# A change to a kernel

A Trainium2 kernel in Tile for eight cores. Each change is traced through the code before it is run; then its result is given, and at the end why.

## The inputs

From the reference program:

~~~python
D_MODEL = 1024
BATCH = 1
SEQ = 2048
DEPTH = 1
CHUNK = 64
RWKV_HEADS = 16
RWKV_HEAD_DIM = 64
RWKV_WIDTH = RWKV_HEADS * RWKV_HEAD_DIM
DECAY_LORA = 64
ICLR_LORA = 64
S5_GROUPS = 32
S5_GROUP_DIM = 16
S5_WIDTH = S5_GROUPS * S5_GROUP_DIM
S5_STATE = 64
SHIFT_WIDTH = 3 * RWKV_WIDTH + DECAY_LORA + ICLR_LORA
IN_WIDTH = SHIFT_WIDTH + RWKV_WIDTH + 2 * S5_WIDTH + 2 * D_MODEL
SPLIT_POINTS = (SHIFT_WIDTH,
                SHIFT_WIDTH + RWKV_WIDTH,
                SHIFT_WIDTH + RWKV_WIDTH + S5_WIDTH,
                SHIFT_WIDTH + RWKV_WIDTH + 2 * S5_WIDTH,
                SHIFT_WIDTH + RWKV_WIDTH + 2 * S5_WIDTH + D_MODEL)
RWKV_SPLITS = (RWKV_WIDTH, 2 * RWKV_WIDTH, 3 * RWKV_WIDTH, 3 * RWKV_WIDTH + DECAY_LORA)
RMS_EPS = 1e-6
LNX_EPS = 64e-5
DT_MIN = 1e-3
DT_MAX = 1e-1
kernel_name = 'rwkv7_s5_gated_hybrid_block'
_first_inputs = setup_float32
_narrow_inputs = setup_float32
~~~

The reference program's inputs, by name, type and shape, before any split over the cores:

~~~text
x: bfloat16 [1, 2048, 1024]
norm_g: bfloat16 [1, 1024]
w_in: bfloat16 [1, 1024, 7296]
mu_shift: bfloat16 [1, 3200]
w0: bfloat16 [1, 1024]
w_up: bfloat16 [1, 64, 1024]
a0: bfloat16 [1, 1024]
a_up: bfloat16 [1, 64, 1024]
k_k: bfloat16 [1, 1024]
k_a: bfloat16 [1, 1024]
r_k: bfloat16 [1, 16, 64]
lnx_g: bfloat16 [1, 1024]
lnx_b: bfloat16 [1, 1024]
lam_re: bfloat16 [1, 32, 64]
lam_im: bfloat16 [1, 32, 64]
log_dt: bfloat16 [1, 32]
b_re: bfloat16 [1, 32, 64, 16]
b_im: bfloat16 [1, 32, 64, 16]
c_re: bfloat16 [1, 32, 16, 64]
c_im: bfloat16 [1, 32, 16, 64]
d_skip: bfloat16 [1, 32, 16]
w_glu: bfloat16 [1, 512, 1024]
b_glu: bfloat16 [1, 1024]
p_a: bfloat16 [1, 1024, 1024]
p_b: bfloat16 [1, 512, 1024]
w_out: bfloat16 [1, 1024, 1024]
final_g: bfloat16 [1024]
~~~

## The kernel

This version passes the check below. Parts that the changes do not touch are left out, as marked.

~~~python
import math
import numpy as np
import ml_dtypes
from concourse import mybir
import concourse.bass as bass
BF = mybir.dt.bfloat16
F32 = mybir.dt.float32
I32 = mybir.dt.int32
A = mybir.AluOpType
AF = mybir.ActivationFunctionType
W8 = ("core_a", "core_b", "hbm")
GROUP = [list(range(8))]
CDEC = math.exp(-0.5)
def input_shard_spec():
    return {
        "w0": (None, W8), "a0": (None, W8), "k_k": (None, W8), "k_a": (None, W8),
        "r_k": (None, W8, None), "lnx_g": (None, W8), "lnx_b": (None, W8),
        "w_up": (None, None, W8), "a_up": (None, None, W8),
        "lam_re": (None, W8, None), "lam_im": (None, W8, None), "log_dt": (None, W8),
        "b_re": (None, W8, None, None), "b_im": (None, W8, None, None),
        "c_re": (None, W8, None, None), "c_im": (None, W8, None, None),
        "d_skip": (None, W8, None),
    }
def _consts():
# ... lines 25 to 27 left out
    def add(name, a):
        nonlocal pos
        a = np.asarray(a, np.float32)
        cols[name] = (pos, pos + a.shape[1])
        parts.append(a)
        pos += a.shape[1]
# ... lines 34 to 36 left out
    def two(m):
        return np.concatenate([m, m], 0)
# ... lines 39 to 55 left out
    add("J9", np.tile(np.arange(9.0), (128, 1)))
    return cols, np.concatenate(parts, 1).astype(ml_dtypes.bfloat16)
def kernel(tc, ins, outs):
    nc = tc.nc
    out = outs[0]
    V, S, G, T, SY = nc.vector, nc.scalar, nc.gpsimd, nc.tensor, nc.sync
    from contextlib import ExitStack
    st = ExitStack()
    with st:
        cp = st.enter_context(tc.sbuf_pool(name="cp", bufs=1))
        wk = st.enter_context(tc.sbuf_pool(name="wk", bufs=2))
        ps = st.enter_context(tc.psum_pool(name="ps", bufs=1))
        pid = nc.partition_id()
        def mm_ps(name, shape=(128, 512), dt=F32):
            return ps.tile(list(shape), dt, name=name, tag="mm", bufs=2)
        def ym_ps(name, shape=(128, 512), dt=F32):
            return ps.tile(list(shape), dt, name=name, tag="ym", bufs=1)
        def wk_ps(name, shape=(128, 8, 64), dt=F32):
            return ps.tile(list(shape), dt, name=name, tag="wkp", bufs=1)
        def tl_ps(name, shape=(128, 512), dt=F32):
            return ps.tile(list(shape), dt, name=name, tag="ym", bufs=1)
        nhalf = cp.tile([128, 16], F32, name="nhalf")
        G.memset(nhalf[:], -0.5)
        ones64 = cp.tile([128, 64], F32, name="ones64")
        G.memset(ones64[:], 1.0)
        cols, cdata = _consts()
        cdram = nc.inline_tensor(cdata, name="kconst")
        ct = cp.tile([128, cdata.shape[1]], BF, name="ct")
        x = ins["x"]
        w_in = ins["w_in"][0]
        xo = wk.tile([128, 2, 1024], BF, name="xo", tag="gt", bufs=1)
        gcol = cp.tile([128, 8], BF, name="gcol")
        for hf in range(2):
            for bb in range(2):
                (SY if bb == 0 else S).dma_start(out=xo[64 * bb:64 * bb + 64, hf, :], in_=x[0, bass.ds(pid * 64 + 1024 * hf + 512 * bb, 64), :])
            if hf == 0:
                S.dma_start(out=ct[:], in_=cdram[:, :])
                SY.dma_start(out=gcol[:], in_=ins["norm_g"][0].rearrange("(k p) -> p k", p=128))
        def C(n):
            a, b_ = cols[n]
            return ct[:, a:b_]
        names = ["mu_r", "mu_k", "mu_v", "mu_x", "w0", "a0", "k_k", "k_a", "r_k", "lnx_g", "lnx_b"]
        NP = len(names)
        pbf = cp.tile([128, NP], BF, name="pbf")
        mu = ins["mu_shift"][0]
        wp = {}
        def load_w(n, src):
            wp[n] = cp.tile([128, 8, 128], BF, name=f"w_{n}")
            SY.dma_start(out=wp[n][:], in_=src.rearrange("(k p) c -> p k c", p=128))
        def load_p(n):
            src = ins[n][0]
            if n == "r_k":
                src = src.rearrange("h n -> (h n)")
            i = names.index(n)
            SY.dma_start(out=pbf[:, i:i + 1], in_=src.unsqueeze(1))
        def load_pw(n, base):
            load_w(n, w_in[:, bass.ds(pid * 128 + base, 128)])
        wup = cp.tile([128, 128], BF, name="wup")
        aup = cp.tile([128, 128], BF, name="aup")
# ... lines 115 to 117 left out
        SY.dma_start(out=pbf[:, 0:3], in_=mu[0:3072].rearrange("(i c) -> c i", i=3)[bass.ds(pid * 128, 128), :])
        SY.dma_start(out=pbf[:, 3:4], in_=mu[3072:3200].unsqueeze(1))
        load_pw("k", 1024)
        SY.dma_start(out=wup[0:64, :], in_=ins["w_up"][0])
        SY.dma_start(out=aup[64:128, :], in_=ins["a_up"][0])
# ... lines 123 to 129 left out
        wp["u"] = cp.tile([128, 8, 128], BF, name="w_u")
        SY.dma_start(out=wp["u"][:, :, 0:64], in_=w_in[:, bass.ds(pid * 64 + 4224, 64)].rearrange("(k p) c -> p k c", p=128))
        G.tensor_copy(wp["u"][:, :, 64:128], wp["u"][:, :, 0:64])
        pf = cp.tile([128, NP], F32, name="pf")
# ... lines 134 to 136 left out
        def P(n):
            i = names.index(n)
            return pf[:, i:i + 1]
        bonesR = cp.tile([128, 128], BF, name="bonesR")
        V.tensor_scalar(bonesR[:], C("bones"), P("r_k"), 1.0, op0=A.mult, op1=A.mult)
        pd = cp.tile([128, 8], F32, name="pd")
        V.tensor_scalar(pd[:, 0:4], pf[:, 0:4], -1.0, 1.0, op0=A.mult, op1=A.add)
        V.tensor_scalar(pd[:, 4:6], pf[:, 4:6], 0.5, 0.0, op0=A.mult, op1=A.add)
        V.tensor_scalar(pd[:, 6:7], P("k_a"), 0.5, 0.0, op0=A.mult, op1=A.add)
        V.tensor_scalar(pd[:, 7:8], P("k_a"), -0.5, 1.0, op0=A.mult, op1=A.add)
        def s5_setup():
            sp = st.enter_context(tc.sbuf_pool(name="s5", bufs=1))
            sc = sp
            scr = wk.tile([128, 2056], F32, name="scr", tag="gt", bufs=1)
            used = [1028]
            def tl(n, shape, dt=F32):
                if n in ("tab", "rho", "xl"):
                    return sp.tile(shape, dt, name=n)
                sz = int(np.prod(shape[1:]))
                w = sz if dt != BF else (sz + 1) // 2
                o = used[0]
                used[0] += w
                assert used[0] <= 2056, (n, used[0])
                v = scr[0:shape[0], o:o + w]
                if dt != F32:
                    v = v.bitcast(dt)[:, 0:sz]
                dims = shape[1:]
                if len(dims) == 2:
                    v = v.rearrange("p (a b) -> p a b", a=dims[0])
                elif len(dims) == 3:
                    v = v.rearrange("p (a b c) -> p a b c", a=dims[0], b=dims[1])
                return v
            lr = tl("lr", [128, 4], BF)
            li = tl("li", [128, 4], BF)
# ... lines 171 to 173 left out
            for h in range(2):
                sl = slice(64 * h, 64 * h + 64)
                SY.dma_start(out=lr[sl], in_=ins["lam_re"][0].rearrange("g p -> p g"))
                SY.dma_start(out=li[sl], in_=ins["lam_im"][0].rearrange("g p -> p g"))
                a, b_ = ("b_re", "b_im") if h == 0 else ("b_im", "b_re")
                SY.dma_start(out=br[sl, 0], in_=ins[a][0].rearrange("g p h -> p g h"))
                SY.dma_start(out=br[sl, 1], in_=ins[b_][0].rearrange("g p h -> p g h"))
                a, b_ = ("c_re", "c_im") if h == 0 else ("c_im", "c_re")
                SY.dma_start(out=cr[:, 0, sl], in_=ins[a][0].rearrange("g h p -> (g h) p"))
                SY.dma_start(out=cr[:, 1, sl], in_=ins[b_][0].rearrange("g h p -> (g h) p"))
            SY.dma_start(out=ld[:], in_=ins["log_dt"][0].partition_broadcast(128))
            dsk = tl("dsk", [128, 4], BF)
# ... lines 186 to 195 left out
            J = C("J9").unsqueeze(1).to_broadcast([128, 4, 9])
# ... lines 197 to 203 left out
            def sincos(ph, ki, r):
                V.tensor_scalar(ki, ph, 1 / (2 * math.pi), 0.0, op0=A.mult, op1=A.add)
                V.scalar_tensor_tensor(out=r, in0=ki, scalar=-2 * math.pi, in1=ph, op0=A.mult, op1=A.add)
                V.tensor_scalar(r, r, -3.1415925, 3.1415925, op0=A.max, op1=A.min)
# ... lines 208 to 213 left out
            io = wk.tile([128, 257], I32, name="io", tag="s5x", bufs=1)
            G.iota(io[:], pattern=[[1, 257]], base=0, channel_multiplier=0)
            iof = wk.tile([128, 257], F32, name="iof", tag="ma", bufs=1)
# ... lines 217 to 250 left out
            Y = tl("Y", [128, 2, 4, 16])
# ... lines 252 to 268 left out
            X = scr[:, 128:256].rearrange("p (a b c) -> p a b c", a=2, b=4)
# ... lines 270 to 273 left out
            def cmul(o, a, pa, b_, pb, n, shape, sgn):
                ta = wk.tile(shape, F32, name=n + "a", tag="s5f", bufs=2)
                tb = wk.tile(shape, F32, name=n + "b", tag="s5f", bufs=2)
                G.tensor_tensor(ta[:], a, pa, op=A.mult)
                V.tensor_tensor(tb[:], b_, pb, op=A.mult)
                V.tensor_tensor(o, ta[:], tb[:], op=(A.add if sgn > 0 else A.subtract))
# ... lines 280 to 282 left out
            CA = sc.tile([128, 4, 16, 16], BF, name="CA")
# ... lines 284 to 286 left out
            M2 = sc.tile([128, 4, 8, 16], BF, name="M2")
            cmul(M2[:], X[:, 1].unsqueeze(2).to_broadcast(sh8), pw[:, 1, :, 1:9].unsqueeze(3).to_broadcast(sh8),
                 X[:, 0].unsqueeze(2).to_broadcast(sh8), pw[:, 0, :, 1:9].unsqueeze(3).to_broadcast(sh8), "m2", sh8, -1)
            Wa = wk.tile([128, 2, 4, 8, 16], BF, name="Wa", tag="e2", bufs=3)
# ... lines 291 to 297 left out
            Wr = wk.tile([128, 2, 4, 8, 16], BF, name="Wr", tag="e2", bufs=3)
            for l in range(8):
                G.tensor_copy(Wr[:, :, :, l, :], Wa[:, :, :, 7 - l, :])
            W = sc.tile([128, 2, 4, 128], BF, name="Wl")
# ... lines 302 to 306 left out
            Bp = wk.tile([128, 4, 15, 16], BF, name="Bp", tag="m2", bufs=2)
# ... lines 308 to 313 left out
            D = sc.tile([128, 4, 128], BF, name="Dm")
# ... lines 315 to 322 left out
            rho = sc.tile([128, 4], F32, name="rho")
            V.tensor_copy(rho[:], mag[:, :, 8])
            xl = sc.tile([128, 4, 1], F32, name="xl")
            return dict(xl=xl, CA=CA, M2=M2, W=W, D=D, rho=rho, tab=tab)
        s5 = {}
        def s5_half(hf, uT):
            if not s5:
                s5.update(s5_setup())
            us = nc.dram_tensor(f"us{hf}", [8, 16, 4, 128], BF)
            for g in range(4):
                SY.dma_start(out=us[:, :, g, :].rearrange("l h c -> h l c"), in_=uT[16 * g:16 * g + 16])
            uU = wk.tile([128, 4, 128], BF, name="uU", tag="uU", bufs=1)
# ... lines 335 to 340 left out
            ra = wk.tile([128, 4, 128], F32, name="ra", tag="s5f", bufs=2)
# ... lines 342 to 345 left out
            rb = wk.tile([128, 4, 128], F32, name="rb", tag="s5f", bufs=2)
            V.tensor_tensor(rb[:], w2[:], tab[:, 0, :, c0 + 1:c0 + 129], op=A.mult)
            V.tensor_tensor(ra[:], ra[:], rb[:], op=A.add)
            xs_ = wk.tile([128, 4, 129], F32, name="xs", tag="s5x", bufs=1)
# ... lines 350 to 353 left out
            for g in range(4):
                V.tensor_tensor_scan(out=xs_[:, g, 1:129], data0=s5["rho"][:, g:g + 1].to_broadcast([128, 128]),
                                     data1=ra[:, g], initial=xs_[:, g, 0:1], op0=A.mult, op1=A.add)
            s5["xs"] = s5["xl"]
            G.tensor_copy(s5["xl"][:], xs_[:, :, 128:129])
            xc = wk.tile([128, 2, 4, 128], BF, name="xc", tag="m2", bufs=2)
            G.tensor_tensor(xc[:, 0], xs_[:, :, 0:128], tab[:, 1, :, c0:c0 + 128], op=A.mult)
            G.tensor_tensor(xc[:, 1], xs_[:, :, 0:128], tab[:, 0, :, c0:c0 + 128], op=A.mult)
            yp = tl_ps("yp", (128, 4, 128))
            for g in range(4):
                T.matmul(yp[:, g], lhsT=s5["CA"][:, g, 8:16].rearrange("p l h -> p (l h)"), rhs=xc[:, 0, g], start=True, stop=False)
                T.matmul(yp[:, g], lhsT=s5["M2"][:, g].rearrange("p l h -> p (l h)"), rhs=xc[:, 1, g], start=False, stop=False)
                T.matmul(yp[:, g], lhsT=s5["D"][:, g], rhs=uU[:, g], start=False, stop=True)
            xh = wk.tile([128, 512], F32, name="xh", tag="s5f", bufs=2)
            ypf = yp[:].rearrange("p g c -> p (g c)")
            S.activation(xh[:], ypf, AF.Copy, scale=0.5)
            s_ = wk.tile([128, 512], F32, name="s_", tag="s5f", bufs=2)
            S.activation(s_[:], xh[:], AF.Square)
            V.tensor_scalar(s_[:], s_[:], 4 * 0.044715, 1.0, op0=A.mult, op1=A.add)
            V.tensor_tensor(s_[:], s_[:], xh[:], op=A.mult)
            S.activation(s_[:], s_[:], AF.Tanh, scale=2 * math.sqrt(2 / math.pi))
            yg = wk.tile([128, 4, 128], BF, name="yg", tag="uU", bufs=1)
            V.scalar_tensor_tensor(out=yg[:].rearrange("p g c -> p (g c)"), in0=s_[:], scalar=1.0, in1=xh[:], op0=A.add, op1=A.mult)
            ys = nc.dram_tensor(f"ys{hf}", [8, 16, 4, 128], BF)
            SY.dma_start(out=ys[:].rearrange("l h g c -> (l h) g c"), in_=yg[:])
            yT = wk.tile([128, 8, 128], BF, name="yT", tag="e2", bufs=3)
            for d in range(2):
                for g in range(4):
                    o = 64 * d + 16 * g
                    SY.dma_start(out=yT[o:o + 16], in_=ys[:, :, g, :].rearrange("l h c -> h l c"))
            yr = wk.tile([128, 8, 2, 64], BF, name="yr", tag="e2", bufs=3)
            for bb in range(2):
                G.tensor_copy(yr[:, :, bb, :].rearrange("p s (c l) -> p l s c", l=8),
                              yT[:, :, 64 * bb:64 * bb + 64].rearrange("p l (s c) -> p l s c", s=8))
            return yr
        def rsq_bcast(sq, scale, addv, floor, n, mm_ps=mm_ps):
            cpv = mm_ps(n + "c", (128, 8))
            for tt in range(4):
                T.matmul(cpv[:, 2 * tt:2 * tt + 2], lhsT=sq[:, 128 * tt:128 * tt + 128], rhs=C("hsel"), start=True, stop=True)
            rn = wk.tile([128, 8], F32, name=n + "rn", tag=n + "rn", bufs=2)
            if floor is not None:
                V.tensor_scalar(rn[:], cpv[:], floor, 0.0, op0=A.max, op1=A.add)
            else:
                V.tensor_scalar(rn[:], cpv[:], scale, addv, op0=A.mult, op1=A.add)
            G.tensor_tensor(rn[:], rn[:], nhalf[:, 0:8], op=A.pow)
            rb_ = wk.tile([128, 8, 64], BF, name=n + "rb", tag=n + "rsb", bufs=1)
            G.tensor_copy(rb_[:], rn[:].unsqueeze(2).to_broadcast([128, 8, 64]))
            bp = mm_ps(n + "b")
            rbf = rb_[:].rearrange("p a b -> p (a b)")
            for tt in range(4):
                T.matmul(bp[:, 128 * tt:128 * tt + 128], lhsT=rbf[:, 128 * tt:128 * tt + 128], rhs=C("ident"), start=True, stop=True)
            return bp
        TAGS = {"sk": ("t1", 3), "kr": ("t1", 3), "sq": ("t1", 3), "ysq": ("y", 3), "tg": ("t1", 3), "bb": ("t1", 3), "ic": ("ic", 1),
                "kh": ("kh", 1), "kk": ("kk", 1), "X0": ("X0", 2), "X": ("X", 4), "T": ("T", 2), "Z1": ("Z", 3),
# ... lines 408 to 410 left out
        def bt(n, shape=(128, 512), dt=BF, bufs=2):
            tag, bufs = TAGS.get(n, (n, 2))
            return wk.tile(list(shape), dt, name=n, tag=tag, bufs=bufs)
        HS = (slice(0, 64), slice(64, 128))
        state = dict(q={})
        hTs = []
        hs = cp.tile([128, 4, 8, 64], BF, name="hs")
        def own_hT():
            for hf in range(2):
                ss = wk.tile([128, 1], F32, name="ss", tag="ss", bufs=2)
                rs = wk.tile([128, 1], F32, name="rs", tag="rs", bufs=2)
                jk = wk.tile([128, 1024], BF, name="jk", tag="e2", bufs=3)
# ... lines 423 to 425 left out
                xs = wk.tile([128, 1024], BF, name="xsn", tag="e2", bufs=3)
# ... lines 427 to 433 left out
        def gather_h(b):
            hg = wk.tile([128, 8, 512], BF, name="hg", tag="hg", bufs=2)
            with tc.collective(replica_groups=GROUP, shared_outs=[hg[:]], sems=1) as cc:
                (recv,) = cc.sems
                inc = cc.remote_dma_broadcast_einops(hg[:], hs[:, b].rearrange("p k f -> p (k f)"), remote_sem=recv, repeat="R p f -> S p R f")
                cc.wait_inc(recv, inc, acquire=[hg[:]])
            hv = hg[:].rearrange("p r (k f) -> p k r f", k=8)
            return [hv[:, k] for k in range(8)]
        def proj(hT, n, N=512):
            p_ = mm_ps("p" + n, (128, N))
            for k in range(8):
                T.matmul(p_[:], lhsT=wp[n][:, k, :], rhs=hT[k], start=(k == 0), stop=(k == 7))
            return p_
        def block(b, hT, uT, ya):
            z = {}
            for i, n in enumerate(("x", "k", "r", "v")):
                mi = {"r": 0, "k": 1, "v": 2, "x": 3}[n]
                p_ = proj(hT, n)
                q = wk.tile([128, 513], BF, name="q" + n, tag="q", bufs=2)
                if b == 0:
                    G.memset(q[:, 0:1], 0.0)
                else:
                    G.tensor_copy(q[:, 0:1], state["q"][n][:])
                S.activation(q[:, 1:513], p_[:], AF.Copy, scale=pf[:, mi:mi + 1])
                cy = wk.tile([128, 1], BF, name="cy" + n, tag="cy" + n, bufs=2)
# ... lines 459 to 462 left out
            S.activation(z["x"][0:64], z["x"][0:64], AF.Tanh)
            pw_ = mm_ps("pw")
            T.matmul(pw_[:], lhsT=wup[:], rhs=z["x"][:], start=True, stop=True)
            thw = bt("thw", dt=F32)
            S.activation(thw[:], pw_[:], AF.Tanh, bias=pd[:, 4:5], scale=0.5)
            pa_ = mm_ps("pa")
            T.matmul(pa_[:], lhsT=aup[:], rhs=z["x"][:], start=True, stop=True)
            tha = bt("tha", dt=F32)
            S.activation(tha[:], pa_[:], AF.Tanh, bias=pd[:, 5:6], scale=0.5)
            cum = thw[:].rearrange("p (c t) -> p c t", c=8)
            for c in range(8):
                V.tensor_tensor_scan(out=cum[:, c, :], data0=ones64[:], data1=thw[:, 64 * c:64 * c + 64], initial=0.0, op0=A.add, op1=A.add)
            Pt = bt("Pt", (128, 8, 66))
            G.memset(Pt[:, :, 1:2], 1.0)
# ... lines 477 to 479 left out
            PC = bt("PC", (128, 8), F32)
            S.activation(PC[:], cum[:, :, 63], AF.Exp, scale=-CDEC / 2)
            dP = bt("dP", (128, 8, 64))
            G.tensor_tensor(dP[:], C("I2").unsqueeze(1).to_broadcast([128, 8, 64]), PC[:].unsqueeze(2).to_broadcast([128, 8, 64]), op=A.mult)
            gp = proj(hT, "ga")
            tg = bt("tg")
            S.activation(tg[:], gp[:], AF.Tanh, scale=0.5)
            gg = bt("gg")
            V.scalar_tensor_tensor(out=gg[:], in0=tg[:], scalar=1.0, in1=gp[:], op0=A.add, op1=A.mult)
            up = proj(hT, "u")
            o = uT[:, :, 64 * (b % 2):64 * (b % 2) + 64].rearrange("p l c -> p c l")
            S.activation(o, up[:].rearrange("p (c l) -> p c l", l=8), AF.Copy)
            ic = bt("ic")
            G.tensor_scalar(ic[:], tha[:], 0.5, 0.5, op0=A.mult, op1=A.add)
            sk = bt("sk")
            S.activation(sk[:], tha[:], AF.Identity, scale=pd[:, 6:7], bias=pd[:, 7:8])
# ... lines 496 to 505 left out
            AR = bt("AR", (128, 8, 128))
# ... lines 507 to 517 left out
            for n, src, rhs in (("Vc", v8(z["v"]), lambda h, c: C("C2")[HS[h], :]),
                                ("Kh", Kt[:], lambda h, c: dP[HS[h], c, :]),
                                ("Bh", Bt[:], lambda h, c: dP[HS[h], c, :]),
                                ("At", AR[:, :, 0:64], lambda h, c: C("nI2")[HS[h], :])):
                p_ = wk_ps(n + "p")
                for c in range(8):
                    for h in range(2):
                        T.matmul(p_[HS[h], c, :], lhsT=src[HS[h], c, :], rhs=rhs(h, c), start=True, stop=True)
                tm[n] = bt("t" + n, (128, 8, 64))
                S.activation(tm[n][:], p_[:], AF.Copy)
            NB = bt("NB", (128, 8, 128))
            KB = bt("KB", (128, 8, 128))
            for dst, src in ((NB, Bt), (KB, Kt)):
                for q4 in range(2):
                    p_ = wk_ps("sc", (128, 4, 128))
                    for c in range(4):
                        for h in range(2):
                            T.matmul(p_[HS[h], c, :], lhsT=src[HS[h], 4 * q4 + c, :], rhs=AR[HS[h], 4 * q4 + c, :], start=True, stop=True)
                    V.tensor_tensor(dst[:, 4 * q4:4 * q4 + 4, :], p_[:], C("smask").unsqueeze(1).to_broadcast([128, 4, 128]), op=A.mult)
            XP = ps.tile([128, 8, 64], F32, name="XP", tag="XP", bufs=1)
            TP = ps.tile([128, 8, 64], F32, name="TP", tag="TP", bufs=1)
            Xm = bt("X", (128, 8, 64))
            Tm = bt("T", (128, 8, 64))
            CQ = (range(0, 4), range(4, 8))
            CS = (slice(0, 4), slice(4, 8))
# ... lines 543 to 547 left out
            for q in range(2):
                X0 = bt("X0", (128, 4, 64))
                V.tensor_tensor(X0[:], NB[:, CS[q], 0:64], C("m1").unsqueeze(1).to_broadcast(sh4), op=A.mult)
                V.tensor_tensor(Xm[:, CS[q], :], X0[:], C("I2").unsqueeze(1).to_broadcast(sh4), op=A.add)
                for c in CQ[q]:
# ... lines 553 to 557 left out
            for m in (2, 4, 8, 16, 32):
                zp = ps.tile([128, 8, 64], F32, name="zz", tag="zz", bufs=1)
                Xn = bt("X", (128, 8, 64))
                Tn = bt("T", (128, 8, 64)) if m != 32 else None
                for q in range(2):
                    for c in CQ[q]:
                        for h in range(2):
                            T.matmul(zp[HS[h], c, :], lhsT=NB[HS[h], c, 0:64], rhs=Tm[HS[h], c, :], start=True, stop=True)
                    Z1 = bt("Z1", (128, 4, 64))
                    V.tensor_tensor(Z1[:], zp[:, CS[q], :], C(f"z{m}").unsqueeze(1).to_broadcast(sh4), op=A.mult)
# ... lines 568 to 571 left out
                        S.activation(Tn[:, CS[q], :], TP[:, CS[q], :], AF.Copy)
                    for c in CQ[q]:
                        for h in range(2):
                            T.matmul(XP[HS[h], c, :], lhsT=Z1[HS[h], c % 4, :], rhs=Xm[HS[h], c, :], start=False, stop=True, skip_group_check=True)
                    S.activation(Xn[:, CS[q], :], XP[:, CS[q], :], AF.Copy)
                Xm, Tm = Xn, Tn
            p_ = wk_ps("wt")
            for c in range(8):
                for h in range(2):
                    T.matmul(p_[HS[h], c, :], lhsT=tm["At"][HS[h], c, :], rhs=Xm[HS[h], c, :], start=True, stop=True)
            WT = bt("WT", (128, 8, 64))
            S.activation(WT[:], p_[:], AF.Copy)
            p_ = wk_ps("lv")
            for c in range(8):
                for h in range(2):
                    T.matmul(p_[HS[h], c, :], lhsT=KB[HS[h], c, 0:64], rhs=tm["Vc"][HS[h], c, :], start=True, stop=True)
            LV = bt("LV", (128, 8, 64))
            S.activation(LV[:], p_[:], AF.Copy)
            return locals()
        def back(L):
            b, Xm, LV, WT, tm, PC, AR, KB, NB, rk, z, gg, ya = (L[n] for n in "b Xm LV WT tm PC AR KB NB rk z gg ya".split())
            if b == 0:
                Sb = wk.tile([128, 64], BF, name="Sb", tag="Sb", bufs=17)
                Sf = wk.tile([128, 64], F32, name="Sf", tag="Sf", bufs=3)
                G.memset(Sb[:], 0.0)
                G.memset(Sf[:], 0.0)
                state["S"] = (Sb, Sf)
            Ss, Us = [], []
            chp = ps.tile([128, 8, 64], F32, name="chp", tag="ch", bufs=1)
            for c in range(8):
                Sb, Sf = state["S"]
                Ss.append(Sb)
                pu = chp[:, 2 * c % 8, :]
                for h in range(2):
                    T.matmul(pu[HS[h], :], lhsT=Xm[HS[h], c, :], rhs=LV[HS[h], c, :], start=True, stop=False)
                for h in range(2):
                    T.matmul(pu[HS[h], :], lhsT=WT[HS[h], c, :], rhs=Sb[HS[h], :], start=False, stop=True)
                U = wk.tile([128, 64], BF, name="U", tag="U", bufs=9)
                S.activation(U[:], pu, AF.Copy)
                Us.append(U)
                pss = chp[:, (2 * c + 1) % 8, :]
                for h in range(2):
                    T.matmul(pss[HS[h], :], lhsT=tm["Kh"][HS[h], c, :], rhs=tm["Vc"][HS[h], c, :], start=True, stop=False)
                for h in range(2):
                    T.matmul(pss[HS[h], :], lhsT=tm["Bh"][HS[h], c, :], rhs=U[HS[h], :], start=False, stop=True)
                Sb2 = wk.tile([128, 64], BF, name="Sb", tag="Sb", bufs=17)
                Sf2 = wk.tile([128, 64], F32, name="Sf", tag="Sf", bufs=3)
                V.scalar_tensor_tensor(out=Sb2[:], in0=Sf[:], scalar=PC[:, c:c + 1], in1=pss, op0=A.mult, op1=A.add)
                V.scalar_tensor_tensor(out=Sf2[:], in0=Sf[:], scalar=PC[:, c:c + 1], in1=pss, op0=A.mult, op1=A.add)
                state["S"] = (Sb2, Sf2)
            yp = ym_ps("yy", (128, 8, 64))
            for c in range(8):
                for h in range(2):
                    o = yp[HS[h], c, :]
                    T.matmul(o, lhsT=Ss[c][HS[h], :], rhs=AR[HS[h], c, 64:128], start=True, stop=False)
                    T.matmul(o, lhsT=tm["Vc"][HS[h], c, :], rhs=KB[HS[h], c, 64:128], start=False, stop=False)
                    T.matmul(o, lhsT=Us[c][HS[h], :], rhs=NB[HS[h], c, 64:128], start=False, stop=True)
            y0 = bt("y0")
            S.activation(y0[:], yp[:].rearrange("p c t -> p (c t)"), AF.Copy)
            ysq = bt("ysq")
            V.tensor_tensor(ysq[:], y0[:], y0[:], op=A.mult)
            rb2 = rsq_bcast(ysq, 1.0 / 64, 64e-5, None, "ln", ym_ps)
            y1 = bt("y1")
            V.tensor_tensor(y1[:], y0[:], rb2[:], op=A.mult)
            bp = ym_ps("bon")
            T.matmul(bp[:], lhsT=bonesR[:], rhs=rk[:], start=True, stop=True)
            bv = bt("bv")
            V.tensor_tensor(bv[:], z["v"][:], bp[:], op=A.mult)
            y2 = bt("y2")
            yav = ya[:, :, b % 2, :]
            v3 = lambda t_: t_[:].rearrange("p (s f) -> p s f", s=8)
            if b == 3:
                V.scalar_tensor_tensor(out=y2[:], in0=y1[:], scalar=P("lnx_g"), in1=bv[:], op0=A.mult, op1=A.add)
                V.scalar_tensor_tensor(out=yav, in0=v3(y2), scalar=P("lnx_b"), in1=v3(gg), op0=A.add, op1=A.mult)
            else:
                S.activation(y2[:], y1[:], AF.Identity, scale=P("lnx_g"), bias=P("lnx_b"))
                G.tensor_tensor(y2[:], y2[:], bv[:], op=A.add)
                G.tensor_tensor(yav, v3(y2), v3(gg), op=A.mult)
        tw = {}
        def own_gates():
            sgd = nc.dram_tensor("sgd", [128, 20, 256], BF)
            m0 = 0
            for tag, nm in (("bigC", 4), ("bigA", 8), ("bigB", 8)):
                wm = cp.tile([128, 8, 128 * nm], BF, name="wm" + tag, tag=tag)
                SY.dma_start(out=wm[:], in_=w_in[:, 4736 + 128 * m0:4736 + 128 * (m0 + nm)].rearrange("(k p) c -> p k c", p=128))
                for mm in range(nm):
                    m = m0 + mm
                    if m % 2 == 0:
                        p_ = tl_ps("pm", (128, 2, 256))
                    for k in range(8):
                        T.matmul(p_[:, m % 2, :], lhsT=wm[:, k, 128 * mm:128 * mm + 128], rhs=hs[:, :, k, :], start=(k == 0), stop=(k == 7))
                    if m % 2 == 1:
                        sg = wk.tile([128, 2, 256], BF, name="sg", tag="sgs", bufs=2)
                        S.activation(sg[:], p_[:], AF.Tanh, scale=0.5)
                        if m < 4:
                            V.scalar_tensor_tensor(out=sg[:], in0=sg[:], scalar=1.0, in1=p_[:], op0=A.add, op1=A.mult)
                        SY.dma_start(out=sgd[:, m - 1:m + 1, :], in_=sg[:])
                m0 += nm
            return sgd
        def tail_weights():
            pa_w = cp.tile([128, 8, 1024], BF, name="pa_w", tag="bigA")
            SY.dma_start(out=pa_w[:], in_=ins["p_a"][0].rearrange("(k p) c -> p k c", p=128))
            wo_w = cp.tile([128, 8, 1024], BF, name="wo_w", tag="bigB")
            SY.dma_start(out=wo_w[:], in_=ins["w_out"][0].rearrange("(k p) c -> p k c", p=128))
            wg = cp.tile([128, 4, 1024], BF, name="wg", tag="bigC")
            SY.dma_start(out=wg[:], in_=ins["w_glu"][0].rearrange("(k p) c -> p k c", p=128))
            pb = cp.tile([128, 4, 1024], BF, name="pb", tag="pb")
            SY.dma_start(out=pb[:], in_=ins["p_b"][0].rearrange("(k p) c -> p k c", p=128))
            bg = cp.tile([128, 128], BF, name="bg")
            G.memset(bg[:], 0.0)
            SY.dma_start(out=bg[0:8, :], in_=ins["b_glu"][0].rearrange("(m c) -> m c", m=8))
            fg = cp.tile([128, 1024], BF, name="fg", tag="fg")
            SY.dma_start(out=fg[:], in_=ins["final_g"][:].partition_broadcast(128))
            tw.update(pa=pa_w, wo=wo_w, wg=wg, pb=pb, bg=bg, fg=fg)
        def a2a(src, n):
            ev = wk.tile([128, 8, 128], BF, name=n, tag="e2", bufs=3)
            with tc.collective(replica_groups=GROUP, shared_outs=[ev[:]], sems=1) as cc:
                (recv,) = cc.sems
                inc = cc.remote_dma_broadcast_einops(ev[:], src, remote_sem=recv, rearrange="R p S f -> S p R f")
                cc.wait_inc(recv, inc, acquire=[ev[:]])
            return ev
        def glu(ev, sg, hf):
            tp_ = tl_ps if hf == 0 else mm_ps
            G.tensor_copy(ev[64:128, 0:8:2, :], ev[64:128, 1:8:2, :])
            tsl = slice(128 * hf, 128 * hf + 128)
            t2 = wk.tile([128, 4, 128], BF, name="t2", tag="t2", bufs=2)
            t3 = wk.tile([128, 4, 128], BF, name="t3", tag="t2", bufs=2)
            for half in (1, 0):
                p_ = tp_("pg", (128, 4, 128))
                for m in range(4):
                    c0 = 512 * half + 128 * m
                    for k in range(4):
                        T.matmul(p_[:, m, :], lhsT=tw["wg"][:, k, c0:c0 + 128], rhs=ev[:, 2 * k, :], start=(k == 0), stop=False)
                    T.matmul(p_[:, m, :], lhsT=tw["bg"][:], rhs=C("ident")[:, 4 * half + m:4 * half + m + 1].to_broadcast([128, 128]), start=False, stop=True)
                if half:
                    S.activation(t2[:], p_[:], AF.Tanh, scale=0.5)
                else:
                    V.scalar_tensor_tensor(out=t3[:], in0=t2[:], scalar=1.0, in1=p_[:], op0=A.add, op1=A.mult)
            yb = wk.tile([128, 4, 128], BF, name="yb", tag="t2", bufs=2)
            V.tensor_tensor(yb[:], t3[:], sg[:, 0:4, :], op=A.mult)
            mb = wk.tile([128, 8, 128], BF, name="mb", tag="mb", bufs=1)
            for q in range(2):
                p_ = tp_("ppb", (128, 4, 128))
                for m in range(4):
                    c0 = 512 * q + 128 * m
                    for k in range(4):
                        T.matmul(p_[:, m, :], lhsT=tw["pb"][:, k, c0:c0 + 128], rhs=yb[:, k, :], start=(k == 0), stop=(k == 3))
                V.scalar_tensor_tensor(out=mb[:, 4 * q:4 * q + 4, :], in0=sg[:, 12 + 4 * q:16 + 4 * q, :], scalar=1.0, in1=p_[:], op0=A.add, op1=A.mult)
            return mb
        def tail(ev, mb, sg, hf):
            tp_ = tl_ps if hf == 0 else mm_ps
            tsl = slice(128 * hf, 128 * hf + 128)
            mg = wk.tile([128, 8, 128], BF, name="mg", tag="m2", bufs=2)
            ma = wk.tile([128, 4, 128], F32, name="ma", tag="ma", bufs=1)
            for q in range(2):
                p_ = tp_("ppa", (128, 4, 128))
                for m in range(4):
                    c0 = 512 * q + 128 * m
                    for k in range(8):
                        T.matmul(p_[:, m, :], lhsT=tw["pa"][:, k, c0:c0 + 128], rhs=ev[:, k, :], start=(k == 0), stop=(k == 7))
                V.scalar_tensor_tensor(out=ma[:], in0=sg[:, 4 + 4 * q:8 + 4 * q, :], scalar=1.0, in1=p_[:], op0=A.add, op1=A.mult)
                V.scalar_tensor_tensor(out=mg[:, 4 * q:4 * q + 4, :], in0=ma[:], scalar=2.0, in1=mb[:, 4 * q:4 * q + 4, :], op0=A.mult, op1=A.add)
            xres = wk.tile([128, 1024], BF, name="xres", tag="e2", bufs=3)
            for bb in range(2):
                SY.dma_start(out=xres[64 * bb:64 * bb + 64, :], in_=x[0, bass.ds(pid * 64 + 1024 * hf + 512 * bb, 64), :])
            xr = []
            s2 = wk.tile([128, 2], F32, name="s2", tag="s2", bufs=2)
            for q in range(2):
                p_ = tp_("pwo")
                for k in range(8):
                    T.matmul(p_[:], lhsT=mg[:, k, :], rhs=tw["wo"][:, k, 512 * q:512 * q + 512], start=(k == 0), stop=(k == 7))
                x2 = wk.tile([128, 512], F32, name="x2", tag="s5f", bufs=2)
                V.scalar_tensor_tensor(out=x2[:], in0=p_[:], scalar=0.125, in1=xres[:, 512 * q:512 * q + 512], op0=A.mult, op1=A.add)
                jk = wk.tile([128, 512], BF, name="jk2", tag="e2", bufs=3)
                S.activation(jk[:], x2[:], AF.Square, accum_out=s2[:, q:q + 1])
                xr.append(x2)
            s3 = wk.tile([128, 1], F32, name="s3", tag="s3", bufs=2)
            V.tensor_tensor(s3[:], s2[:, 0:1], s2[:, 1:2], op=A.add)
            V.tensor_scalar(s3[:], s3[:], 1.0 / 1024, 1e-6, op0=A.mult, op1=A.add)
            G.tensor_tensor(s3[:], s3[:], nhalf[:, 0:1], op=A.pow)
            o_ = wk.tile([128, 1024], BF, name="o_", tag="m2", bufs=2)
            for q in range(2):
                V.scalar_tensor_tensor(out=o_[:, 512 * q:512 * q + 512], in0=xr[q][:], scalar=s3[:], in1=tw["fg"][:, 512 * q:512 * q + 512], op0=A.mult, op1=A.mult)
            for q in range(2):
                gt = wk.tile([128, 8, 512], BF, name="gt", tag="gt", bufs=1)
                with tc.collective(replica_groups=GROUP, shared_outs=[gt[:]], sems=1) as cc:
                    (recv,) = cc.sems
                    inc = cc.remote_dma_broadcast_einops(gt[:], o_[:, 512 * q:512 * q + 512], remote_sem=recv, repeat="R p f -> S p R f")
                    cc.wait_inc(recv, inc, acquire=[gt[:]])
                for bb in range(2):
                    o = 1024 * hf + 512 * bb
                    SY.dma_start(out=out[0, o:o + 512, 512 * q:512 * q + 512].rearrange("(r p) f -> p r f", p=64), in_=gt[64 * bb:64 * bb + 64])
        own_hT()
        hT = {0: gather_h(0), 1: gather_h(1)}
        for tag in ("bigC", "bigA", "bigB", "pb", "fg"):
            hold = cp.tile([128, 1], BF, name="hold", tag=tag)
            G.tensor_copy(hold[:], hT[1][0][:, 0, 0:1])
        sgd = None
        for hf in range(2):
            uT = wk.tile([128, 8, 128], BF, name="uT", tag="uT", bufs=1)
            ya = wk.tile([128, 8, 2, 64], BF, name="ya", tag="ya", bufs=2)
            for b in (2 * hf, 2 * hf + 1):
                L = block(b, hT[b], uT, ya)
                if b < 2:
                    hT[b + 2] = gather_h(b + 2)
                if b == 0:
                    sgd = own_gates()
                    tail_weights()
                if b == 1:
                    s5.update(s5_setup())
                if b % 2:
                    yr = s5_half(hf, uT)
                    evs = a2a(yr[:].rearrange("p s b f -> p s (b f)"), "evs")
                if b == 2:
                    finish0()
                if b == 3:
                    sg = wk.tile([128, 20, 128], BF, name="sgh", tag="sgh", bufs=1)
                    SY.dma_start(out=sg[:], in_=sgd[:, :, 128 * hf:128 * hf + 128])
                    mb = glu(evs, sg, hf)
                back(L)
            eva = a2a(ya[:].rearrange("p s b f -> p s (b f)"), "eva")
            if hf == 0:
                def finish0(evs=evs, eva=eva):
                    sg = wk.tile([128, 20, 128], BF, name="sgh", tag="sgh", bufs=1)
                    SY.dma_start(out=sg[:], in_=sgd[:, :, 0:128])
                    tail(eva, glu(evs, sg, 0), sg, 0)
            else:
                tail(eva, mb, sg, 1)
~~~

## The check

Each version is built for the chip and then run in the instruction-level simulator with its race detector on. The run must end, and the outputs must be finite and agree with the reference within bounds. A version can fail by a data race, a semaphore race, a deadlock, NaN or inf, wrong values, a read of memory that it has not written, or a refusal by the build. The simulator fills memory that was never written with NaN and refuses most reads of bytes that still belong to an earlier tile. Tile gives a tile its slot at its first write; tiles of one tag take their slots in the order in which the code first writes them, while other ready work may be reordered; a deadlock over slots is found when the kernel is built.

## Change 1, to the kernel above

~~~diff
--- before.py
+++ after.py
@@ -83,7 +83,7 @@
         ct = cp.tile([128, cdata.shape[1]], BF, name="ct")
         x = ins["x"]
         w_in = ins["w_in"][0]
-        xo = wk.tile([128, 2, 1024], BF, name="xo", tag="gt", bufs=1)
+        xo = wk.tile([128, 2, 1024], BF, name="xo", tag="hg", bufs=2)
         gcol = cp.tile([128, 8], BF, name="gcol")
         for hf in range(2):
             for bb in range(2):
@@ -147,7 +147,7 @@
         def s5_setup():
             sp = st.enter_context(tc.sbuf_pool(name="s5", bufs=1))
             sc = sp
-            scr = wk.tile([128, 2056], F32, name="scr", tag="gt", bufs=1)
+            scr = cp.tile([128, 2048], F32, name="scr", tag="bigC")
             used = [1028]
             def tl(n, shape, dt=F32):
                 if n in ("tab", "rho", "xl"):
@@ -156,7 +156,7 @@
                 w = sz if dt != BF else (sz + 1) // 2
                 o = used[0]
                 used[0] += w
-                assert used[0] <= 2056, (n, used[0])
+                assert used[0] <= 2048, (n, used[0])
                 v = scr[0:shape[0], o:o + w]
                 if dt != F32:
                     v = v.bitcast(dt)[:, 0:sz]
@@ -376,12 +376,12 @@
             V.scalar_tensor_tensor(out=yg[:].rearrange("p g c -> p (g c)"), in0=s_[:], scalar=1.0, in1=xh[:], op0=A.add, op1=A.mult)
             ys = nc.dram_tensor(f"ys{hf}", [8, 16, 4, 128], BF)
             SY.dma_start(out=ys[:].rearrange("l h g c -> (l h) g c"), in_=yg[:])
-            yT = wk.tile([128, 8, 128], BF, name="yT", tag="e2", bufs=3)
+            yT = wk.tile([128, 8, 128], BF, name="yT", tag="yt", bufs=2)
             for d in range(2):
                 for g in range(4):
                     o = 64 * d + 16 * g
                     SY.dma_start(out=yT[o:o + 16], in_=ys[:, :, g, :].rearrange("l h c -> h l c"))
-            yr = wk.tile([128, 8, 2, 64], BF, name="yr", tag="e2", bufs=3)
+            yr = wk.tile([128, 8, 2, 64], BF, name="yr", tag="yt", bufs=2)
             for bb in range(2):
                 G.tensor_copy(yr[:, :, bb, :].rearrange("p s (c l) -> p l s c", l=8),
                               yT[:, :, 64 * bb:64 * bb + 64].rearrange("p l (s c) -> p l s c", s=8))
@@ -467,7 +467,7 @@
             S.activation(thw[:], pw_[:], AF.Tanh, bias=pd[:, 4:5], scale=0.5)
             pa_ = mm_ps("pa")
             T.matmul(pa_[:], lhsT=aup[:], rhs=z["x"][:], start=True, stop=True)
-            tha = bt("tha", dt=F32)
+            tha = bt("tha")
             S.activation(tha[:], pa_[:], AF.Tanh, bias=pd[:, 5:6], scale=0.5)
             cum = thw[:].rearrange("p (c t) -> p c t", c=8)
             for c in range(8):
@@ -525,8 +525,8 @@
                         T.matmul(p_[HS[h], c, :], lhsT=src[HS[h], c, :], rhs=rhs(h, c), start=True, stop=True)
                 tm[n] = bt("t" + n, (128, 8, 64))
                 S.activation(tm[n][:], p_[:], AF.Copy)
-            NB = bt("NB", (128, 8, 128))
-            KB = bt("KB", (128, 8, 128))
+            NB = bt("NB", (128, 8, 128), bufs=3)
+            KB = bt("KB", (128, 8, 128), bufs=3)
             for dst, src in ((NB, Bt), (KB, Kt)):
                 for q4 in range(2):
                     p_ = wk_ps("sc", (128, 4, 128))
@@ -575,13 +575,13 @@
                             T.matmul(XP[HS[h], c, :], lhsT=Z1[HS[h], c % 4, :], rhs=Xm[HS[h], c, :], start=False, stop=True, skip_group_check=True)
                     S.activation(Xn[:, CS[q], :], XP[:, CS[q], :], AF.Copy)
                 Xm, Tm = Xn, Tn
-            p_ = wk_ps("wt")
+            p_ = ps.tile([128, 8, 64], F32, name="wt", tag="zz", bufs=1)
             for c in range(8):
                 for h in range(2):
                     T.matmul(p_[HS[h], c, :], lhsT=tm["At"][HS[h], c, :], rhs=Xm[HS[h], c, :], start=True, stop=True)
             WT = bt("WT", (128, 8, 64))
             S.activation(WT[:], p_[:], AF.Copy)
-            p_ = wk_ps("lv")
+            p_ = ps.tile([128, 8, 64], F32, name="lv", tag="zz", bufs=1)
             for c in range(8):
                 for h in range(2):
                     T.matmul(p_[HS[h], c, :], lhsT=KB[HS[h], c, 0:64], rhs=tm["Vc"][HS[h], c, :], start=True, stop=True)
@@ -649,9 +649,10 @@
                 G.tensor_tensor(yav, v3(y2), v3(gg), op=A.mult)
         tw = {}
         def own_gates():
-            sgd = nc.dram_tensor("sgd", [128, 20, 256], BF)
             m0 = 0
             for tag, nm in (("bigC", 4), ("bigA", 8), ("bigB", 8)):
+                if tag == "bigA":
+                    yield
                 wm = cp.tile([128, 8, 128 * nm], BF, name="wm" + tag, tag=tag)
                 SY.dma_start(out=wm[:], in_=w_in[:, 4736 + 128 * m0:4736 + 128 * (m0 + nm)].rearrange("(k p) c -> p k c", p=128))
                 for mm in range(nm):
@@ -667,14 +668,11 @@
                             V.scalar_tensor_tensor(out=sg[:], in0=sg[:], scalar=1.0, in1=p_[:], op0=A.add, op1=A.mult)
                         SY.dma_start(out=sgd[:, m - 1:m + 1, :], in_=sg[:])
                 m0 += nm
-            return sgd
         def tail_weights():
             pa_w = cp.tile([128, 8, 1024], BF, name="pa_w", tag="bigA")
             SY.dma_start(out=pa_w[:], in_=ins["p_a"][0].rearrange("(k p) c -> p k c", p=128))
             wo_w = cp.tile([128, 8, 1024], BF, name="wo_w", tag="bigB")
             SY.dma_start(out=wo_w[:], in_=ins["w_out"][0].rearrange("(k p) c -> p k c", p=128))
-            wg = cp.tile([128, 4, 1024], BF, name="wg", tag="bigC")
-            SY.dma_start(out=wg[:], in_=ins["w_glu"][0].rearrange("(k p) c -> p k c", p=128))
             pb = cp.tile([128, 4, 1024], BF, name="pb", tag="pb")
             SY.dma_start(out=pb[:], in_=ins["p_b"][0].rearrange("(k p) c -> p k c", p=128))
             bg = cp.tile([128, 128], BF, name="bg")
@@ -682,7 +680,7 @@
             SY.dma_start(out=bg[0:8, :], in_=ins["b_glu"][0].rearrange("(m c) -> m c", m=8))
             fg = cp.tile([128, 1024], BF, name="fg", tag="fg")
             SY.dma_start(out=fg[:], in_=ins["final_g"][:].partition_broadcast(128))
-            tw.update(pa=pa_w, wo=wo_w, wg=wg, pb=pb, bg=bg, fg=fg)
+            tw.update(pa=pa_w, wo=wo_w, pb=pb, bg=bg, fg=fg)
         def a2a(src, n):
             ev = wk.tile([128, 8, 128], BF, name=n, tag="e2", bufs=3)
             with tc.collective(replica_groups=GROUP, shared_outs=[ev[:]], sems=1) as cc:
@@ -691,7 +689,7 @@
                 cc.wait_inc(recv, inc, acquire=[ev[:]])
             return ev
         def glu(ev, sg, hf):
-            tp_ = tl_ps if hf == 0 else mm_ps
+            tp_ = mm_ps
             G.tensor_copy(ev[64:128, 0:8:2, :], ev[64:128, 1:8:2, :])
             tsl = slice(128 * hf, 128 * hf + 128)
             t2 = wk.tile([128, 4, 128], BF, name="t2", tag="t2", bufs=2)
@@ -719,7 +717,7 @@
                 V.scalar_tensor_tensor(out=mb[:, 4 * q:4 * q + 4, :], in0=sg[:, 12 + 4 * q:16 + 4 * q, :], scalar=1.0, in1=p_[:], op0=A.add, op1=A.mult)
             return mb
         def tail(ev, mb, sg, hf):
-            tp_ = tl_ps if hf == 0 else mm_ps
+            tp_ = mm_ps
             tsl = slice(128 * hf, 128 * hf + 128)
             mg = wk.tile([128, 8, 128], BF, name="mg", tag="m2", bufs=2)
             ma = wk.tile([128, 4, 128], F32, name="ma", tag="ma", bufs=1)
@@ -753,7 +751,7 @@
             for q in range(2):
                 V.scalar_tensor_tensor(out=o_[:, 512 * q:512 * q + 512], in0=xr[q][:], scalar=s3[:], in1=tw["fg"][:, 512 * q:512 * q + 512], op0=A.mult, op1=A.mult)
             for q in range(2):
-                gt = wk.tile([128, 8, 512], BF, name="gt", tag="gt", bufs=1)
+                gt = wk.tile([128, 8, 512], BF, name="gt", tag="hg", bufs=2)
                 with tc.collective(replica_groups=GROUP, shared_outs=[gt[:]], sems=1) as cc:
                     (recv,) = cc.sems
                     inc = cc.remote_dma_broadcast_einops(gt[:], o_[:, 512 * q:512 * q + 512], remote_sem=recv, repeat="R p f -> S p R f")
@@ -766,34 +764,42 @@
         for tag in ("bigC", "bigA", "bigB", "pb", "fg"):
             hold = cp.tile([128, 1], BF, name="hold", tag=tag)
             G.tensor_copy(hold[:], hT[1][0][:, 0, 0:1])
-        sgd = None
-        for hf in range(2):
-            uT = wk.tile([128, 8, 128], BF, name="uT", tag="uT", bufs=1)
-            ya = wk.tile([128, 8, 2, 64], BF, name="ya", tag="ya", bufs=2)
-            for b in (2 * hf, 2 * hf + 1):
-                L = block(b, hT[b], uT, ya)
-                if b < 2:
-                    hT[b + 2] = gather_h(b + 2)
-                if b == 0:
-                    sgd = own_gates()
-                    tail_weights()
-                if b == 1:
-                    s5.update(s5_setup())
-                if b % 2:
-                    yr = s5_half(hf, uT)
-                    evs = a2a(yr[:].rearrange("p s b f -> p s (b f)"), "evs")
-                if b == 2:
-                    finish0()
-                if b == 3:
-                    sg = wk.tile([128, 20, 128], BF, name="sgh", tag="sgh", bufs=1)
-                    SY.dma_start(out=sg[:], in_=sgd[:, :, 128 * hf:128 * hf + 128])
-                    mb = glu(evs, sg, hf)
-                back(L)
-            eva = a2a(ya[:].rearrange("p s b f -> p s (b f)"), "eva")
-            if hf == 0:
-                def finish0(evs=evs, eva=eva):
-                    sg = wk.tile([128, 20, 128], BF, name="sgh", tag="sgh", bufs=1)
-                    SY.dma_start(out=sg[:], in_=sgd[:, :, 0:128])
-                    tail(eva, glu(evs, sg, 0), sg, 0)
-            else:
-                tail(eva, mb, sg, 1)
+        sgd = nc.dram_tensor("sgd", [128, 20, 256], BF)
+        def load_sg(hf):
+            sg = wk.tile([128, 20, 128], BF, name="sgh", tag="sgh", bufs=1)
+            SY.dma_start(out=sg[:], in_=sgd[:, :, 128 * hf:128 * hf + 128])
+            return sg
+        uT, ya, evs, eva = [], [], [], []
+        for b in range(4):
+            hf = b // 2
+            if b % 2 == 0:
+                uT.append(wk.tile([128, 8, 128], BF, name="uT", tag="uT", bufs=1))
+                ya.append(wk.tile([128, 8, 2, 64], BF, name="ya", tag="ya", bufs=2))
+            L = block(b, hT[b], uT[hf], ya[hf])
+            if b < 2:
+                hT[b + 2] = gather_h(b + 2)
+            if b == 0:
+                gates = own_gates()
+                next(gates)
+                with tc.high_priority(-900):
+                    for _ in gates:
+                        pass
+                tail_weights()
+            if b == 1:
+                s5.update(s5_setup())
+                wg = cp.tile([128, 4, 1024], BF, name="wg", tag="bigC")
+                SY.dma_start(out=wg[:], in_=ins["w_glu"][0].rearrange("(k p) c -> p k c", p=128))
+                tw["wg"] = wg
+            if b % 2:
+                yr = s5_half(hf, uT[hf])
+                evs.append(a2a(yr[:].rearrange("p s b f -> p s (b f)"), "evs"))
+            if b == 3:
+                with tc.high_priority(-1500):
+                    sg = load_sg(0)
+                    tail(eva[0], glu(evs[0], sg, 0), sg, 0)
+                sg = load_sg(1)
+                mb = glu(evs[1], sg, 1)
+            back(L)
+            if b % 2:
+                eva.append(a2a(ya[hf][:].rearrange("p s b f -> p s (b f)"), "eva"))
+        tail(eva[1], mb, sg, 1)
~~~

### Trace

1. Hunks in order.
   - `xo` moves from tag `gt` (1 slot) to `hg` (2 slots).
   - `scr` moves from `wk`/`gt`, 2056 wide, to `cp`/`bigC`, 2048 wide; the assert limit follows.
   - `yT` and `yr` leave `e2` for a new tag `yt`, 2 slots.
   - `tha` becomes bf16.
   - `NB` and `KB` are called with `bufs=3`.
   - `wt` and `lv` PSUM tiles move from `wkp` to `zz`.
   - `own_gates` becomes a generator, with `sgd` outside it.
   - `wg` leaves `tail_weights` and is loaded at b == 1.
   - `glu` and `tail` always take PSUM from `mm`.
   - `gt` moves to tag `hg`.
   - The main loop is flattened: the half-0 tail moves from b == 2 to b == 3 under `tc.high_priority(-1500)`, and the bigA and bigB gates run under `-900`.

2. Tag `hg`, two slots of 8*512*2 = 8192 bytes. First writes in code order: xo (4096 bytes), hg0, hg1, hg2, hg3, then gt four times. xo takes one slot and hg0 the other. Does hg1 wait for something coded later? It needs xo released; the visible users of xo are its loads, and own_hT (partly left out) runs before both gathers. hg2 needs hg0, whose readers are block(0)'s projections, coded before `hT[b + 2] = gather_h(b + 2)`. hg3 likewise follows block(1). The first gt needs hg2, read by block(2), and the second needs hg3, read by block(3). Both blocks precede `tail(eva[0], ...)`, which sits in `if b == 3` after `block`. Had the tail stayed at b == 2, gt q = 1 would have waited on block(3), but it moved. The two later gt wait on the out DMAs of the first two, coded earlier.

3. Can a peer write gt into a slot where this core still reads hg3? The tile is named in `shared_outs=[gt[:]]`, the same form by which hg2 reuses hg0. The program and its addresses are the same on all cores.

4. Tag `bigC`, one slot: hold, wmbigC, scr, wg. Sizes: wmbigC 8*512*2 = 8192, scr 2048*4 = 8192, wg 4*1024*2 = 8192, so the slot does not grow. wmbigC's last reads are the matmuls for m = 0..3, run by `next(gates)` at b == 0. scr's first write is at b == 1. Is any scr view read after wg takes the slot? s5_setup returns xl, CA, M2, W, D, rho and tab. CA, M2, W and D come from `sc.tile`, as do rho and xl, and tab is excluded from scr by `if n in ("tab", "rho", "xl")`. The visible s5_half lines read only those. wg is written after s5_setup, and its first reader is glu at b == 3 through `tw["wg"] = wg`.

5. Does scr still fit at 2048? `used` starts at 1028, leaving 1020 words. Visible takers: lr and li 2 each, dsk 2, Y 2*4*16 = 128. ld, br, cr and the other takers are partly left out, so the sum cannot be formed. The visible slice `scr[:, 128:256]` lies low. A left-out slice reaching column 2056 would cover the area where lr and its neighbours live; nothing printed shows one. This stays open as a build risk.

6. Tag `e2`, three slots. After setup (Wa, Wr): evs0, eva0, evs1, then in the half-0 tail xres, jk2, jk2, then eva1, xres, jk2, jk2. When evs1 lands, all three are full. Does xres starve? evs0 is last read by glu's pg matmuls for hf 0, which need wg, bg and mm, and no e2 slot; that frees one. eva0 is last read by the pa matmuls, coded before xres, which frees a second. The two jk2 are written and never read, so each is released at once. evs1 is held until glu(evs1) without blocking anyone. eva1 then takes a free slot. No cycle.

7. Tag `yt`: yT0, yr0, yT1, yr1 on two slots of 2048 bytes. yT1 needs yT0, read by the G copies; yr1 needs yr0, the source of the evs0 exchange, two blocks back. Space: `gt` leaves (8224 bytes), `yt` adds 4096, and tha shrinks by 1024 per slot, so `wk` falls.

8. `bt("NB", ..., bufs=3)`: does this give three slots? Inside bt, `tag, bufs = TAGS.get(n, (n, 2))` overwrites the argument. It has no effect, so NB and KB keep their former depth. The order block(b), back(b) is unchanged, so no new overlap relies on the third slot.

9. PSUM `zz`, one bank: zp for m = 2..32, then wt, then lv, each 8*64*4 = 2048 bytes. wt waits for the mask reads of the last zp, lv for the WT copy; both are coded before. Each output is a single start-and-stop matmul, so the whole-bank clear by a first matmul, which the Trainium skill's PSUM page describes, erases no open sum. The bank count stays 2+1+1+1+1+1+1 = 8.

10. The generator. First trip: tag "bigC", no yield, m = 0..3 written to `sgd[:, m - 1:m + 1, :]`. At "bigA" it yields with m0 = 4. Resuming gives m = 4..11, then 12..19. `p_` is created at even m, and 4 and 12 are even. `sgd` is assigned in the enclosing function before `own_gates()` is called. All 20 rows are written before load_sg in code, and the DRAM dependence is tracked.

11. Do the lowered priorities make a cycle? `ym` order is the pm tiles, then back(0)'s yy. Delayed gates hold back(0) behind them, and block(2) may then stall on NB. The gates need only hs, bigA/bigB, ym and sgs, none held by block(1) or block(2), so they run once other work is blocked. pa_w waits for the bigA gates, coded earlier. How `high_priority` treats a negative value is not documented; it is assumed to lower priority.

12. At b == 3: `sgh` has one slot, and sg1 waits for tail 0's reads (glu, ma), which do not depend on sg1. mb1 waits for mb0's read in mg, coded earlier. `m2`: xc1, mg0, o_0, mg1, o_1, each freed by earlier code. `s5f`: both x2 are freed by o_. In `mm`, each glu and tail tile is evacuated before more than two are needed. uT[0] is last read in s5_half(0), before uT[1] is written.

13. Values and legality. tha in bf16 feeds ic (already bf16) and sk; the added rounding is about 2^-9 of a value within ±1, comparable to ic's own. G reads it from SBUF, not PSUM. `eva[0]` and `evs[0]` are appended at b == 1, and `sg`, `mb` at the last call are the half-1 tiles.

14. Weighing. No visible line yields a fault. The riskiest new access is gt landing over hg3, closed by the tail being coded after `block(3)` and by `shared_outs`. What remains is unseen: the scr total against 2048 and slot order under the lowered priorities. The forecast is a pass, with a build refusal or a slot deadlock as the residue.

Verdict before the run: it passes the check (chance of passing: 80 in 100).

### Result

The version passed the check.

## Why change 1 passed

A near version deadlocked:

~~~text
concourse.bass_interp.DeadlockException: Deadlock detected!
Tile scr_1892 (needed by I-1906, InstMemset from kernel.py::186) is waiting for a slot of tag 'bigC' of pool 'cp' (bufs=1); all of that tag's slots are held by wg_1061.
Tile sgh_4051 (needed by I-4052, InstDMACopy from kernel.py::772) is waiting for a slot of tag 'sgh' (without tag= or offset=, a tile's tag is its name) of pool 'wk' (bufs=1); all of that tag's slots are held by sgh_3840.
Tile zv_3212 (needed by I-3213, InstTensorScalarPtr from kernel.py::462) is waiting for a slot of tag 'zv' (without tag= or offset=, a tile's tag is its name) of pool 'wk' (bufs=2); all of that tag's slots are held by zv_1327, zv_2402.
[cut]
~~~

From that version to this one:

~~~diff
--- before.py
+++ after.py
@@ -674,6 +674,4 @@
             wo_w = cp.tile([128, 8, 1024], BF, name="wo_w", tag="bigB")
             SY.dma_start(out=wo_w[:], in_=ins["w_out"][0].rearrange("(k p) c -> p k c", p=128))
-            wg = cp.tile([128, 4, 1024], BF, name="wg", tag="bigC")
-            SY.dma_start(out=wg[:], in_=ins["w_glu"][0].rearrange("(k p) c -> p k c", p=128))
             pb = cp.tile([128, 4, 1024], BF, name="pb", tag="pb")
             SY.dma_start(out=pb[:], in_=ins["p_b"][0].rearrange("(k p) c -> p k c", p=128))
@@ -683,5 +681,5 @@
             fg = cp.tile([128, 1024], BF, name="fg", tag="fg")
             SY.dma_start(out=fg[:], in_=ins["final_g"][:].partition_broadcast(128))
-            tw.update(pa=pa_w, wo=wo_w, wg=wg, pb=pb, bg=bg, fg=fg)
+            tw.update(pa=pa_w, wo=wo_w, pb=pb, bg=bg, fg=fg)
         def a2a(src, n):
             ev = wk.tile([128, 8, 128], BF, name=n, tag="e2", bufs=3)
@@ -790,4 +788,7 @@
             if b == 1:
                 s5.update(s5_setup())
+                wg = cp.tile([128, 4, 1024], BF, name="wg", tag="bigC")
+                SY.dma_start(out=wg[:], in_=ins["w_glu"][0].rearrange("(k p) c -> p k c", p=128))
+                tw["wg"] = wg
             if b % 2:
                 yr = s5_half(hf, uT[hf])
~~~

The near version broke on slot order on `bigC`, which has one slot in `cp`. Tile fills the slots of a tag in the order of the first writes in the code. This version writes hold, wmbigC, `scr`, then `wg`, because `wg = cp.tile([128, 4, 1024], BF, name="wg", tag="bigC")` stands after `s5.update(s5_setup())`. `scr` is used up inside s5_setup: CA, M2, W, D, rho and xl come from `sc.tile`, and `tl` sends tab to `sp.tile`. So `scr` frees the slot, and `wg` holds it until its last reads in glu.

The near version wrote `wg` in tail_weights at b == 0, ahead of `scr`. The message names that pair: scr_1892 needs `bigC`, held by wg_1061. `wg` is released only after glu for evs[1]; glu reads evs, s5_half produces evs, and s5_half needs the results of s5_setup, which writes `scr`. That closes the cycle. The waits on `sgh` and `zv` are likely consequences: `sgh_3840` is probably the half-0 gates held for glu, and `zv` is likely held for a back whose ym tile queues behind s5_half's yp.

The kernel before the change also loaded `wg` in tail_weights; there `scr` had `tag="gt"`, so the two never shared a slot. The rule on slot order is the stated check; the cycle is in code and message.

On a chip. No chip run of this version is shown, and a pass in the simulator leaves that open.

The trace in hindsight. Step 4 decided it: it orders wmbigC, scr, wg and shows that nothing printed reads scr after s5_setup, though it does not name the cycle that the reverse order makes.

Step 2 is false in "gt q = 1 would have waited on block(3)". With two `hg` slots, q = 1 could take the slot of the q = 0 gt once its out DMA ends, while hg3 keeps the other (not run). For the same reason "the second needs hg3" is not forced.

Recounted and right: 8224, 4096 and 2048 bytes, eight PSUM banks, rows 0 to 19.

The pass settles step 5's scr total, the slot order in step 11 and the rounding in step 13, for the simulator. Steps 4 and 5 lean on left-out lines; step 11 guesses what a negative priority means.

To carry over. When a scratch tile is moved onto a one-slot tag, list that tag's tiles in first-write order and check that no earlier holder's last reader depends on the result of a later one.
